# A change to a kernel

A Trainium2 kernel in raw Bass. Each change is traced through the code before it is run; then its result is given, and at the end why.

## The inputs

From the reference program:

~~~python
D_MODEL = 1024
BATCH = 1
SEQ = 512
DEPTH = 2
N_EVEN = (DEPTH + 1) // 2
N_ODD = DEPTH // 2
NSA_HEADS = 8
HEAD_DIM = 64
KV_GROUPS = 2
HEADS_PER_GROUP = NSA_HEADS // KV_GROUPS
N_BRANCH = 3
CMP_BLOCK = 32
CMP_STRIDE = 16
CMP_HIDDEN = 128
SEL_BLOCK = 64
SEL_TOPK = 8
WINDOW = 512
Q_BLOCK = 128
FORCE_BONUS = 1e4
NEG = -1e30
POOL_WIDTH = D_MODEL // 2
POOL_WINDOWS = (2, 4, 8, 16)
POOL_GROUPS = len(POOL_WINDOWS)
POOL_GROUP_DIM = POOL_WIDTH // POOL_GROUPS
NSA_WIDTH = NSA_HEADS * HEAD_DIM
KV_WIDTH = KV_GROUPS * HEAD_DIM
GATE_WIDTH = NSA_HEADS * N_BRANCH
IN_WIDTH = NSA_WIDTH + N_BRANCH * 2 * KV_WIDTH + GATE_WIDTH + POOL_WIDTH
MIX_WIDTH = NSA_WIDTH + POOL_WIDTH
CONV_WIDTH = 31
FFN_HIDDEN = -(-8 * D_MODEL // (3 * 256)) * 256
DEPTH_2 = 1
GLA_HEADS = 4
GLA_DK = 64
GLA_DV = 128
GLA_QK_DIM = GLA_HEADS * GLA_DK
GLA_V_DIM = GLA_HEADS * GLA_DV
GATE_RANK = 16
GATE_NORMALIZER = 16.0
CHUNK = 64
CONV_DIM = 512
CONV_WIDTH_2 = 3
IN_DIM = sum(IN_SPLITS)
def setup_inputs(seed=0):
    out = dict(first_inputs(seed))
    for name, value in second_inputs(seed + 1).items():
        if name != "x":
            out[name + "_2"] = value
    return out
def setup_inputs(seed=0):
    import zlib
    import numpy as np
    out = dict(_drawn_inputs(seed))
    spreads = {}
    factors = {'cmp_pos_k': 8.0,
     'conv_b_pw1': 3.768,
     'conv_ln_b': 4.489,
     'conv_b_pw2': 2.701,
     'b_gate_2': 3.8,
     'gn_g_2': 3.755,
     'ln3_g_2': 27.76}
    for name, (base, spread) in spreads.items():
        noise = np.random.default_rng([zlib.crc32(name.encode()), seed]).standard_normal(out[name].shape)
        drawn = base * np.exp(spread * noise) if base else spread * noise
        out[name] = __import__('jax').numpy.asarray(drawn.astype(out[name].dtype))
    for name, factor in factors.items():
        out[name] = (out[name] * factor).astype(out[name].dtype)
    return out
~~~

## The kernel

This version passes the check below. Parts that the changes do not touch are left out, as marked.

~~~python
from contextlib import ExitStack
import concourse.bass as bass
from concourse import mybir
F32 = mybir.dt.float32
F32R = mybir.dt.float32r
ALU = mybir.AluOpType
ACT = mybir.ActivationFunctionType
AXX = mybir.AxisListType.X
P = 128
S = 512
TB = S // P
D = 1024
KD = D // P
SLOT = 2048
# ... lines 15 to 21 left out
CONV = 31
# ... lines 23 to 26 left out
CH = 64
NCH = S // CH
GH, GDK, GDV = 4, 64, 128
LEVELS = (32, 16, 8, 4, 2, 1)
RANK, RANKS = 16, 32
PHASES = [
# ... lines 33 to 35 left out
    ("q2", 1, 2), ("glr", 1, 1), ("k2", 1, 2), ("v2", 2, 2), ("cb2", 2, 2), ("ccx", 4, 2), ("g2", 2, 2), ("mix2", 4, 2),
    ("up3", KF, 2), ("dn3", 16, 0.5), ("ple", 8, 2),
]
N0, T0, F0 = {}, {}, {}
_n = _t = _f = 0
for _name, _c, _per in PHASES:
    N0[_name], T0[_name], F0[_name] = _n, _t, _f
# ... lines 43 to 62 left out
BOTH = P + CONV * KD
class Chain:
    def __init__(self, eng, sem):
        self.eng, self.sem, self.base, self.j = eng, sem, 0, 0
    def link(self, ins, behind=0):
# ... lines 68 to 70 left out
    def loop(self, i, per, first=0):
        self.before = self.base + self.j
        self.base, self.j, self.per = i * per + (self.before - first * per), 0, per
# ... lines 74 to 78 left out
def program(nc, t):
    ctx = ExitStack()
    with ctx:
# ... lines 82 to 88 left out
        raw = sb("raw", [P, 2, SLOT])
        whi = sb("whi", [P, 2, SLOT], F32R)
        wlo = sb("wlo", [P, 2, SLOT], F32R)
        x = sb("x", [P, KD, S])
        act_hi = sb("act_hi", [P, KD, S], F32R)
        act_lo = sb("act_lo", [P, KD, S], F32R)
# ... lines 95 to 99 left out
        par = sb("par", [P, 4 * P])
# ... lines 101 to 103 left out
        t2 = sb("t2", [P, 2, S])
# ... lines 105 to 127 left out
             ("nmx", [P, 2, GR, TB], F32), ("sm", [P, 2, GR, TB], F32), ("rec", [P, GR, TB], F32),
             ("rg", [P, GR, TB], F32), ("cmx", [P, 32], F32), ("csm", [P, 32], F32),
         ])
        otmp = t2[:, 0].rearrange("p (g b d) -> p g b d", g=GR, b=TB)
        def flat(v):
            return v.rearrange("p k n -> p (k n)")
        def probs(p, g, qb):
            w = (qb + 1) * P
            if p % 2 == 0:
                return s_sb[:, g, OFF[qb]:OFF[qb] + w]
            return {3: sq[:, g], 2: vf[:, g, 0:w], 0: vf[:, g, 384:S], 1: sqacc[:, g * 256:(g + 1) * 256]}[qb]
        pts = [pt[:, :], flat(up[:, :, :])[:, 0:1280]]
        biases = [[biast[:, 0], biast[:, 1]], [wsum[:, 0, 0:S], wsum[:, 1, 0:S]]]
        gsig = t2[0:24, 0]
        cbias = s_sb[:, 1, 0:TB * 256].rearrange("p (b c) -> p b c", b=TB)
        c2 = acc[:, 0:2, :]
        cmpf = acc[:, 2:4, :].rearrange("p b c -> p (b c)")[:, 0:16 * 62].rearrange("p (k n) -> p k n", k=16)
        y_f = [t1[:, 0], t1[:, 1], t3[:, 0], t3[:, 1]]
        q_f, k_f = up[:, :, PPAD:], t2
        kvc = pc_t = pt[:, 0:2 * S].rearrange("p (j t) -> p j t", j=2)
        hid_hi, hid_lo = region([("hid_hi", [P, KF, S], F32R), ("hid_lo", [P, KF, S], F32R)])
        z, zc, mean, zsum, z_hi, z_lo, tap_hi, tap_lo, diag_hi, diag_lo, z0_hi, minus = region([
            ("z", [P, 2, CPAD + S], F32), ("zc", [P, KD, S], F32), ("mean", [P, S], F32), ("zsum", [P, S], F32),
            ("z_hi", [P, 2, CPAD + S], F32R), ("z_lo", [P, 2, CPAD + S], F32R),
            ("tap_hi", [P, CONV * KD], F32R), ("tap_lo", [P, CONV * KD], F32R),
            ("diag_hi", [P, 2, PELAST, P], F32R), ("diag_lo", [P, 2, PELAST, P], F32R),
            ("z0_hi", [P, S], F32R), ("minus", [P, P], F32R),
        ])
        (q2, k2, v2f, v2, gs, cbt, ccx, at, glr, wgu, la, la2, scan1, bc, qkd, glm, kdt, qe) = region([
            ("q2", [P, 2, S], F32), ("k2", [P, 2, S], F32), ("v2f", [P, GH, S], F32),
            ("v2", [P, TB, GH * GDV], F32), ("gs", [P, GH, S], F32), ("cbt", [P, 4, S], F32),
            ("ccx", [P, 2, 2 + S], F32), ("at", [P, GH, S], F32), ("glr", [P, S], F32), ("wgu", [P, 256], F32),
            ("la", [P, 2 * S], F32), ("la2", [P, 2 * S], F32), ("scan1", [P, 2 * S], F32),
            ("bc", [P, 2 * S], F32), ("qkd", [P, 2, 2 * S], F32), ("glm", [P, len(LEVELS), CH], F32),
# ... lines 162 to 167 stand in the diff
        state = qkd[:, :, :].rearrange("p c (n v) -> p c n v", v=GDV)
        pf_hi, pf_lo = region([("pf_hi", [P, 2, S], F32R), ("pf_lo", [P, 2, S], F32R)])
        ps = [ctx.enter_context(nc.psum_tensor(f"ps{i}", [P, S], F32)) for i in range(8)]
        silu = ps[4], ps[6]
        raw_full = [sem("raw_full0"), sem("raw_full1")]
        hi_done, split_done = sem("hi_done"), sem("split_done")
        panel_done, tile_done, bank_free = sem("panel_done"), sem("tile_done"), sem("bank_free")
        def bank(tile):
            return ps[tile % 4]
        block = ctx.enter_context(nc.Block())
        @block.sync
        def _(sp):
            def load(n, slot, halves):
                if not (isinstance(n, int) and n < 2):
                    sp.wait_ge(split_done, n - 1)
                for dst, src in halves:
                    sp.dma_start(dst, src).then_inc(raw_full[slot], 16)
            def slot8(s):
                return raw[:, s].rearrange("p (k j c) -> p k j c", k=KD, j=2)
            def cols256(w, c0, s):
                v = w.rearrange("(k p) n -> p k n", p=P)
                r = raw[:, s].rearrange("p (k c) -> p k c", k=KD)
                return [(r[:, 0:4, :], v[:, 0:4, c0]), (r[:, 4:8, :], v[:, 4:8, c0])]
            def pair(w, c0, c1, s):
                v = w.rearrange("(k p) n -> p k n", p=P)
                r = slot8(s)
                return [(r[:, :, 0, :], v[:, :, c0]), (r[:, :, 1, :], v[:, :, c1])]
            def straight(name, count, halves):
                for i in range(count):
                    n = N0[name] + i
                    load(n, n % 2, halves(i, n % 2))
            def looped(name, count, halves):
                with sp.Fori(0, count // 2) as i:
                    for j in range(2):
# ... lines 202 to 205 left out
            sp.dma_start(par[:, 0:P], t["par"][:, 0:P]).then_inc(sem("gains_in"), 16)
# ... lines 207 to 210 left out
            sp.dma_start(par[:, P:], t["par"][:, P:]).then_inc(sem("par_in"), 16)
# ... lines 212 to 217 left out
            for name in ("ck", "cv"):
                w1 = t["cmp_k_w1" if name == "ck" else "cmp_v_w1"][0].rearrange("(k p) n -> p k n", p=P)
                straight(name, 1, lambda i, s: [
                    (raw[:, s].rearrange("p (k c) -> p k c", c=P)[:, a:a + 8], w1[:, a:a + 8]) for a in (0, 8)])
            for j, name in enumerate(("kvs", "kvw")):
                straight(name, 1, lambda i, s: cols256(w, bass.ds(768 + 256 * j, 256), s))
            straight("pool", 1, lambda i, s: [
                (raw[:, s, 0:512].rearrange("p (g e) -> p g e", g=4)[:, a:a + 2],
                 t["pool_w"][0].rearrange("g c e -> c g e")[:, a:a + 2]) for a in (0, 2)])
            looped("mix", 4, lambda i, s: cols256(t["mix_w_out"][0], bass.ds(i * 256, 256), s))
            def ffn(up, dn, wg, wu, wd, off):
                looped(up, KF, lambda i, s: pair2(wg, bass.ds(i * 128, 128), wu, bass.ds(off + i * 128, 128), s))
                wdv = wd.rearrange("(h k p) n -> p h k n", p=P, h=2)
                r = [raw[:, s, 0:KHALF * P].rearrange("p (k c) -> p k c", k=KHALF) for s in range(2)]
# ... lines 232 to 248 left out
            straight("q2", 1, lambda i, s: cols256(w2, bass.ds(0, 256), s))
            straight("glr", 1, lambda i, s: [
                (raw[:, s, 0:KD * RANKS].rearrange("p (k c) -> p k c", c=RANKS)[:, a:a + 4],
                 w2.rearrange("(k p) n -> p k n", p=P)[:, a:a + 4, 1536:1536 + RANKS]) for a in (0, 4)])
# ... lines 253 to 259 left out
            def ple(i, s):
                r = raw[:, s, 0:1280].rearrange("p (k c) -> p k c", c=P)
# ... lines 262 to 269 left out
        def _(pool):
# ... lines 271 to 282 left out
            def biases_of(r):
                if r >= 2:
                    pool.wait_ge(sem("s_taken"), 3 * (2 * r - 2))
                for g in range(GR):
                    c = r + g * HPG
                    ins = pool.tensor_tensor(biases[r % 2][g], dist[:, :], slopes[:, c:c + 1].broadcast_to([P, S]),
# ... lines 289 to 292 left out
            for gi in range(4):
                pool.wait_ge(bank_free, T0["u"] + gi + 5)
                src, lo, w = up[:, gi], 0, 2 << gi
                for lev in range(gi + 1):
                    step = 1 << lev
                    lo += step
                    dst = wsum[:, lev % 2]
                    own.link(pool.tensor_tensor(dst[:, lo:], src[:, lo:], src[:, lo - step:PPAD + S - step], ALU.add))
# ... lines 301 to 309 left out
            own.link(pool.tensor_tensor(tap_lo[:, :], par[:, P:P + CONV * KD], tap_hi[:, :].bitcast(F32),
                                        ALU.subtract))
            pool.memset(zsum[:, :], 0.0).then_inc(sem("zsum_ready"), 1)
            def add_channels(i, m):
# ... lines 314 to 316 left out
                pool.tensor_tensor(zsum[:, :].unsqueeze(1), zsum[:, :].unsqueeze(1), zc[:, m:m + 1, :], ALU.add)\
# ... lines 318 to 321 left out
            def diagonals(m):
                j = m % 2
                n = N0["pw1"] + m + 1
                pool.wait_ge(hi_done, n + 1)
                pool.wait_ge(split_done, n)
                pool.tensor_tensor(wlo[:, n % 2], raw[:, n % 2], whi[:, n % 2].bitcast(F32), ALU.subtract)\
                    .then_inc(split_done, 1)
                pool.wait_ge(sem("conv_done"), m + 1)
                for src, dst in ((tap_hi, diag_hi), (tap_lo, diag_lo)):
                    count = petaps(m)
                    w = src[:, :].bitcast(F32).rearrange("p (t m) -> p t m", m=KD)[:, 0:count, m:m + 1]
                    ins = pool.tensor_tensor(dst[:, j, 0:count], ident[:, :].unsqueeze(1).broadcast_to([P, count, P]),
                                             w.broadcast_to([P, count, P]), ALU.mult)
# ... lines 335 to 338 left out
                if m == KD - 1:
                    pool.wait_ge(sem("ln_act"), 1 + 1)
                    pool.tensor_tensor(zc[:, 0:1, :], zc[:, 0:1, :], mean[:, :].unsqueeze(1), ALU.add)\
# ... lines 342 to 349 left out
            for k in range(OWN, KD):
                pool.tensor_tensor(zc[:, k:k + 1, :], zc[:, k:k + 1, :], mean[:, :].unsqueeze(1), ALU.subtract)\
                    .then_inc(sem("ln_pool"), 1)
            pool.wait_ge(bank_free, T0["q2"] + 4)
            pool.memset(wgu[:, :], 0.0).then_inc(sem("gla_set"), 1)
            pool.wait_ge(sem("gla_set"), 1)
            for g in range(P // RANKS):
                pool.dma_start(wgu[g * RANKS:g * RANKS + RANK, :], t["w_gate_up_2"][0]).then_inc(sem("gla_consts"), 16)
# ... lines 358 to 363 left out
            def distance(lev):
                m = LEVELS[lev] if lev < len(LEVELS) else CH // 2
                last = m - 1 if lev < len(LEVELS) else CH - 1
# ... lines 367 to 370 left out
                ends = b3[:, :, last:last + 1].broadcast_to([P, 2 * S // (2 * m), 2 * m])
# ... lines 372 to 374 left out
            def short_conv(k):
                pool.wait_ge(sem("ccx_ready"), k + 1)
                for tap in range(3):
                    col = COL["conv_w_2"] + tap * 4 + k
                    own.link(pool.tensor_tensor(t3[:, min(tap, 1)], ccx[:, k % 2, tap:tap + S],
                                                par[:, col:col + 1].broadcast_to([P, S]), ALU.mult))
# ... lines 381 to 395 left out
        def _(act):
            seq = Chain(act, sem("act_seq"))
            def hi(n, i=0, cols=SLOT):
                act.wait_ge(raw_full[n % 2], 32 * i + 32 * ((n + 1) // 2))
                if n >= 2:
                    act.wait_ge(panel_done, 2 * i + (n - 1))
                act.activation(whi[:, n % 2, 0:cols], raw[:, n % 2, 0:cols], ACT.Copy).then_inc(hi_done, 1)
# ... lines 403 to 408 left out
            def gain(q, k):
                return par[:, bass.ds(NORMS[q] + k, 1)]
# ... lines 411 to 421 left out
            for half in range(2):
                act.wait_ge(sem(f"w{half}_in"), 16)
                a = slice(half * SLOT // 2, (half + 1) * SLOT // 2)
                act.activation(whi[:, 0, a], raw[:, 0, a], ACT.Copy).then_inc(hi_done if half else sem("w0_hi"), 1)
                for k in range(4 * half, 4 * half + 4):
                    if k % 2 == 0:
                        act.wait_ge(sem(f"x{k // 2}_in"), 16)
                    cast(act_hi[:, k], x[:, k], f"xhi{MIX}", gain(MIX, k))
            hi(N0["q"] + 1)
# ... lines 431 to 433 left out
            hi(N0["q"] + 2)
# ... lines 435 to 439 left out
            hi(N0["kvc"] + 1)
            hi(N0["gate"] + 1)
            act.wait_ge(bank_free, T0["gate"] + 5)
            act.activation(gsig, t1[0:24, 0], ACT.Sigmoid).then_inc(sem("gate_sig"), 1)
            for i in range(2):
                hi(N0["u"] + i + 1)
            for j, name in enumerate(("ck", "cv")):
# ... lines 447 to 450 left out
                hi(N0[name] + 1)
# ... lines 452 to 458 left out
            hi(N0["kvs"] + 1)
# ... lines 460 to 462 left out
            hi(N0["kvw"] + 1)
# ... lines 464 to 483 left out
            for gi in range(4):
                act.wait_ge(sem("d_ready"), gi + 1)
                cast(act_hi[:, 4 + gi], up[:, gi, PPAD:], "d_hi")
            for g in range(GR):
                exps(0, g)
            for p in range(2 * HPG):
# ... lines 490 to 495 left out
                if p < 4:
                    act.wait_ge(bank_free, T0["pool"] + p + 5)
                    cast(act_hi[:, 4 + p], y_f[p], "y_hi")
            hi(N0["pool"] + 1)
            for k in range(4):
                act.wait_ge(sem("oT_ready"), k + 1)
                cast(act_hi[:, k], ps[4 + k][:, :], "o_hi")
            def late(q, name, use, ahead=0):
                for i in range(4):
                    if i >= ahead:
                        hi(N0[name] + i + 1)
                    for k in (2 * i, 2 * i + 1):
                        if k == KD - 1:
                            for kk in range(KD - 1):
                                act.wait_ge(sem("act_free"), 7 * use + kk + 1)
                                cast(act_hi[:, kk], x[:, kk], f"xhi{q}", gain(q, kk))
                        act.wait_ge(bank_free, T0[name] + k + 5)
                        if k == KD - 1:
                            act.wait_ge(panel_done, N0[name] + 4)
                            cast(act_hi[:, k], x[:, k], f"xhi{q}", gain(q, k))
                        square(q, k, x[:, k])
            late(FFN1, "mix", 0)
            def ffn(f, q, up_, dn, qn):
                hi(N0[up_] + 1)
                root(q)
                def hidden(i, j, more):
# ... lines 522 to 525 left out
                    if more:
                        hi(N0[up_] + j + 2, i)
# ... lines 528 to 532 left out
                with act.Fori(0, 2) as i:
                    for j in range(4):
                        for h in range(2):
                            hi(N0[dn] + 2 * j + h + 1, 4 * i)
                        act.wait_ge(bank_free, 4 * i + (T0[dn] + j + 5))
                        xk = x[:, bass.ds(4 * i + j, 1), :]
                        if qn == FINAL:
# ... lines 540 to 543 left out
                            cast(act_hi[:, bass.ds(4 * i + j, 1), :], xk, f"xhi{GLAIN}",
                                 par[:, bass.ds(4 * i + (BOTH + j), 1)])
                        else:
                            square(qn, 4 * i + j, xk, j)
                            cast(act_hi[:, bass.ds(4 * i + j, 1), :], xk, f"xhi{qn}", gain(qn, 4 * i + j))
# ... lines 549 to 551 left out
            cast(tap_hi[:, :], par[:, P:P + CONV * KD], "tap_hi")
            for m in range(KD):
                hi(N0["pw1"] + m + 1)
                b = COL["conv_b_pw1"] + 8 + m
                act.wait_ge(sem("glu_gate"), m + 1)
                act.activation(t3[:, m % 2], t2[:, m % 2], ACT.Sigmoid, bias=par[:, b:b + 1])\
                    .then_inc(sem("glu_sig"), 1)
                act.wait_ge(sem("z_ready"), m + 1)
                act.wait_ge(sem("conv_done"), m + 1)
                cast(z_hi[:, m % 2], z[:, m % 2], "z_hi")
                if m == 1:
                    act.wait_ge(sem("zc_ready"), 3)
                    cast(z0_hi[:, :], zc[:, 0], "ln_act")
                if m == KD - 1:
                    act.wait_ge(sem("ln_pe"), 1)
                    act.activation(mean[:, :], bank(T0["pw1"] + 12)[:, :], ACT.Copy).then_inc(sem("ln_act"), 1)
                    act.wait_ge(sem("ln_pool"), 1)
                    square(LN, KD - 3, zc[:, 0])
                if m >= 2:
                    act.wait_ge(sem("zc_ready"), m + 2)
                    square(LN, m - 2 if m < KD - 1 else KD - 2, zc[:, m - 1])
            hi(N0["pw2"] + 1)
            act.activation(spare, eps5[:, :], ACT.Sqrt)
            act.wait_ge(sem("zc_ready"), KD + 2)
            square(LN, KD - 1, zc[:, KD - 1])
            act.wait_ge(sem("ln_pe"), 2 + 1)
            act.activation(mean[:, :], ps[4][:, :], ACT.Copy).then_inc(sem("ln_act"), 1)
            act.wait_ge(sem("ln_dve"), 1 + 1)
            act.activation(tok_rstd, tok_rstd, ACT.Sqrt, bias=eps5[:, :]).then_inc(sem("std_ready"), 1)
            seq.link(act.activation(spare, eps5[:, :], ACT.Silu))
            for k in range(KD):
                act.wait_ge(sem("ln_scaled"), k + 1)
                if k >= 2:
                    act.wait_ge(sem("zlo"), k - 1)
                seq.link(act.activation(silu[k % 2][:, :], t1[:, k % 2], ACT.Silu,
                                        scale=par[:, COL["conv_ln_g"] + k:COL["conv_ln_g"] + k + 1],
                                        bias=par[:, COL["conv_ln_b"] + k:COL["conv_ln_b"] + k + 1]))
# ... lines 589 to 595 stand in the diff
            act.wait_ge(sem("second_sum"), 1)
            act.activation(tok_rstd, tok_sum, ACT.Sqrt, bias=eps6[:, :], scale=1.0 / D).then_inc(sem("std_ready"), 1)
            def decay(lev):
                act.wait_ge(sem("dd_ready"), lev + 1)
                if lev:
                    act.wait_ge(sem("kd_ready"), lev)
                seq.link(act.activation(ex[:, :], dd[:, :], ACT.Abs))
                act.activation(ex[:, :], ex[:, :], ACT.Exp, scale=-1.0).then_inc(sem("ex_ready"), 1)
            hi(N0["glr"] + 1)
            hi(N0["k2"] + 1)
            act.wait_ge(sem("logit_ready"), 2)
            seq.link(act.activation(la2[:, :], la[:, :], ACT.Abs))
            seq.link(act.activation(la2[:, :], la2[:, :], ACT.Exp, scale=-1.0))
            act.activation(la2[:, :], la2[:, :], ACT.Ln, bias=1.0).then_inc(sem("softplus_ready"), 1)
            for i in range(2):
                hi(N0["v2"] + i + 1)
            decay(0)
            for i in range(2):
                hi(N0["cb2"] + i + 1)
                decay(1 + i)
            for i in range(3):
                hi(N0["ccx"] + i + 1)
                decay(3 + i)
            hi(N0["ccx"] + 4)
            act.wait_ge(sem("dd_ready"), len(LEVELS) + 1)
            act.wait_ge(sem("kd_ready"), len(LEVELS))
            act.activation(ex[:, :], dd[:, :], ACT.Exp).then_inc(sem("ex_ready"), 1)
            act.activation(la2[:, :], bc[:, :], ACT.Exp).then_inc(sem("ebc_ready"), 1)
            def gate_tile(k):
                act.wait_ge(bank_free, T0["g2"] + k + 5)
                act.activation(gs[:, k], gs[:, k], ACT.Silu).then_inc(sem("gs_ready"), 1)
            hi(N0["g2"] + 1)
            gate_tile(0)
            gate_tile(1)
            hi(N0["g2"] + 2)
# ... lines 631 to 638 left out
            for k in range(4):
                act.wait_ge(sem("yc_ready"), k + 1)
                cast(act_hi[:, 4 + k], cbt[:, k], "yc_hi")
            for h in range(GH):
                act.wait_ge(sem("go_out"), h + 1)
                cast(act_hi[:, h], t1[:, h % 2], "go_hi")
# ... lines 645 to 650 left out
            hi(N0["ple"] + 1, cols=10 * P)
            root(PLE)
            def ple(i, j, more):
                act.wait_ge(bank_free, 4 * i + (T0["ple"] + 2 * j + 5))
                act.activation(t3[:, j], t1[:, j], ACT.Sigmoid).then_inc(sem("ple_sig"), 1)
                if more:
                    hi(N0["ple"] + j + 2, i, cols=10 * P)
# ... lines 658 to 666 left out
        def _(pe):
# ... lines 668 to 671 left out
            def slot(n, k, width=256, c0=0):
                a = slice(k * width + c0, k * width + c0 + P)
                return whi[:, n % 2, a], wlo[:, n % 2, a]
            def act_k(k):
                return act_hi[:, k], act_lo[:, k]
            def tile(T, i4, lhs, rhs, ks, sig, start=True, stop=True, act_wait=None, last=True):
                if start:
                    pe.wait_ge(bank_free, i4 + (T + 1))
                for k in ks:
                    if act_wait:
                        pe.wait_ge(*(act_wait(k) if callable(act_wait) else (sem(act_wait), k + 1)))
                    ins = mm3(bank(T)[:, :], lhs(k), rhs(k), start and k == ks[0], stop and k == ks[-1])
                if last:
                    ins.then_inc(sig, 1)
            def panel2(name, j, i=0, lhs=None, act_wait=None, after=None, ks=range(KD)):
                n, T = N0[name] + j, T0[name] + 2 * j
                pe.wait_ge(split_done, 2 * i + (n + 1))
                for c in range(2):
                    f = lhs(n, c) if lhs else (lambda k: slot(n, k, 256, c * P))
                    tile(T + c, 4 * i, f, act_k, ks, panel_done if c else tile_done,
# ... lines 692 to 694 left out
            def first_panel(name, act_wait, mid=None):
                n, T = N0[name], T0[name]
                pe.wait_ge(split_done, n + 1)
                pe.wait_ge(bank_free, T + 2)
                for k in range(KD):
# ... lines 700 to 702 left out
                    for c in range(2):
                        ins = mm3(bank(T + c)[:, :], slot(n, k, 256, c * P), act_k(k), k == 0, k == KD - 1)
                        if k == KD - 1:
                            ins.then_inc(panel_done if c else tile_done, 1)
            def last_panel(name):
                n, T = N0[name] + 3, T0[name] + 6
                pe.wait_ge(split_done, n + 1)
                tile(T, 0, lambda k: slot(n, k), act_k, range(KD), tile_done)
                pe.wait_ge(bank_free, T + 2)
                for k in range(KD):
                    mm3(bank(T + 1)[:, :], slot(n, k, 256, P), act_k(k), k == 0, k == KD - 1)\
# ... lines 714 to 722 left out
            def repeat_rstd(count, src=tok_rstd, dst=5):
                pe.wait_ge(sem("tok_inv"), count)
                for b in range(TB):
                    ins = pe.matmul(ps[dst][:, b * P:(b + 1) * P], src[:, b:b + 1].broadcast_to([P, P]),
# ... lines 727 to 730 left out
            tile(T0["q"], 0, lambda k: slot(0, k), act_k, range(4), tile_done, stop=False, act_wait=f"act{MIX}",
                 last=False)
            pe.wait_ge(split_done, 1)
# ... lines 734 to 738 left out
            pe.wait_ge(split_done, n + 1)
# ... lines 740 to 747 left out
            for j, name in enumerate(("ck", "cv")):
                n, T = N0[name], T0[name]
                pe.wait_ge(split_done, n + 1)
                pe.wait_ge(sem("cmp_lo"), j + 1)
                pe.wait_ge(bank_free, T + 1)
                for k in range(16):
                    ins = mm3(bank(T)[:, 0:62], slot(n, k, P), (cmp_hi[:, k], cmp_lo[:, k]), k == 0, k == 15)
# ... lines 755 to 795 left out
            def scores(p, blocks, sig):
# ... lines 797 to 805 left out
                ins.then_inc(sem(sig), 1)
# ... lines 807 to 839 left out
            def pool_groups(gs):
                pe.wait_ge(split_done, n + 1)
# ... lines 842 to 874 left out
            def ffn(f, q, up_, dn):
# ... lines 876 to 880 left out
                n, T = N0[dn], T0[dn]
                with pe.Fori(0, 2) as i:
                    for j in range(4):
                        for h in range(2):
                            m = n + 2 * j + h
                            pe.wait_ge(split_done, 8 * i + (m + 1))
                            pe.wait_ge(sem("hidden_lo"), KF * f + KHALF * (h + 1))
                            tile(T + j, 4 * i, lambda k: slot(m, k, P),
# ... lines 889 to 910 left out
            pe.matmul(bank(T0["pw1"] + 12)[:, :], minus[:, :], z0_hi[:, :], start=True, stop=True)\
# ... lines 912 to 919 left out
            offsets = bank(T0["pw1"] + 13)
            pe.wait_ge(sem("zsum_ready"), KD)
            add_tokens(offsets, zsum, True)
            pe.wait_ge(sem("sq_added"), 8 * LN + 7)
            add_tokens(ps[5], sqacc, True)
            pe.wait_ge(sem("zc_ready"), KD + 2)
            add_tokens(offsets, zc[:, KD - 1]).then_inc(sem("ln_pe"), 1)
            pe.wait_ge(sem("sq_ready"), 8 * LN + 8)
            add_tokens(ps[5], sq[:, (KD - 1) % 2]).then_inc(sem("sq_added"), 1)
            pe.wait_ge(sem("ln_dve"), 1)
            for out in (ps[4], bank(T0["pw1"] + 12)):
                for b in range(TB):
                    ins = pe.matmul(out[:, b * P:(b + 1) * P], tok_first[:, b:b + 1].broadcast_to([P, P]), ident[:, :],
                                    start=True, stop=True)
                ins.then_inc(sem("ln_pe"), 1)
            repeat_rstd(1, tok_rstd, 7)
            first_panel("pw2", "zlo")
            panel2("pw2", 1)
            panel2("pw2", 0, 1)
            last_panel("pw2")
            ffn(1, FFN2, "up2", "dn2")
            n, T = N0["q2"], T0["q2"]
            pe.wait_ge(split_done, n + 1)
            tile(T, 0, lambda k: slot(n, k), act_k, range(KD), tile_done, act_wait=f"act{GLAIN}")
            pe.wait_ge(sem("sq_added"), 8 * GLAIN + 8)
            for c, part in enumerate((sqacc, rstd)):
                for b in range(TB):
                    ins = pe.matmul(ps[4][:, c * TB + b:c * TB + b + 1], part[:, b * P:(b + 1) * P], ones[:, 0:1],
                                    start=True, stop=True)
            ins.then_inc(sem("sumsq"), 2)
            tile(T + 1, 0, lambda k: slot(n, k, 256, P), act_k, range(KD), panel_done)
            repeat_rstd(3)
            repeat_rstd(3, tok_first, 6)
            n, T = N0["glr"], T0["glr"]
# ... lines 954 to 966 stand in the diff
            tile(T, 0, lambda k: slot(n, k), act_k, range(KD), tile_done)
            pe.wait_ge(bank_free, T0["glr"] + 5)
            pe.wait_ge(sem("gla_consts"), 16 * (1 + groups))
            for c in range(2):
                pe.matmul(ps[4 + c][:, :], wgu[:, c * P:(c + 1) * P], glr[:, :], start=True, stop=True)\
                    .then_inc(sem("logit_mm"), 1)
            tile(T + 1, 0, lambda k: slot(n, k, 256, P), act_k, range(KD), panel_done)
            def values(half):
                if half:
                    pe.wait_ge(sem("v2_copied"), 2)
                else:
                    pe.wait_ge(bank_free, T0["v2"] + 8)
                    pe.wait_ge(sem("logit_ready"), 2)
                for w in (2 * half, 2 * half + 1):
                    for h in range(GH):
                        ins = pe.transpose(ps[4 + w % 2][:, h * P:(h + 1) * P], v2f[:, h, w * P:(w + 1) * P],
                                           ident[:, :])
                    ins.then_inc(sem("v2T_ready"), 1)
            def head(h):
                return slice((h % 2) * GDK, (h % 2 + 1) * GDK), h // 2, (h % 2) * 2 + h // 2
            def self_scores(c):
                pe.wait_ge(sem("v2_copied"), TB)
                if c:
                    pe.wait_ge(sem("self_added"), 2)
                for w in range(TB):
                    for half in range(2):
                        part = head(2 * c + half)[0]
                        ins = pe.matmul(ps[4 + half][:, w * P:(w + 1) * P], k2[part, c, w * P:(w + 1) * P],
                                        q2[part, c, w * P:(w + 1) * P], start=True, stop=True)
                        if w == TB - 1:
                            ins.then_inc(sem("self_scores"), 1)
            def level(lev):
                m = LEVELS[lev]
                pe.wait_ge(sem("kd_ready"), lev + 1)
# ... lines 1001 to 1070 left out
            for h in range(GH):
                for b in range(TB):
                    c = h * TB + b
                    ins = pe.matmul(ps[4 + (h + 1) % 4][:, b * P:(b + 1) * P],
                                    head_rstd[:, c:c + 1].broadcast_to([P, P]), ident[:, :], start=True, stop=True)
# ... lines 1076 to 1082 left out
            def ple(i, j, **kw):
                n, T = N0["ple"] + j, T0["ple"] + 2 * j
                pe.wait_ge(split_done, 2 * i + (n + 1))
                tile(T, 4 * i, lambda k: slot(n, k, P), act_k, range(KD), tile_done, act_wait=kw.get("act_wait"))
# ... lines 1087 to 1089 left out
                tile(T + 1, 4 * i, lambda k: slot(n, KD + k, P), lambda k: (pf_hi[:, k], pf_lo[:, k]), range(2),
# ... lines 1091 to 1099 left out
        def _(ve):
            seq = Chain(ve, sem("dve_seq"))
            def lo(n, i=0, cols=SLOT):
                ve.wait_ge(hi_done, 2 * i + (n + 1))
                a = slice(0, cols)
                ve.tensor_tensor(wlo[:, n % 2, a], raw[:, n % 2, a], whi[:, n % 2, a].bitcast(F32), ALU.subtract)\
                    .then_inc(split_done, 1)
            def first(name, j, i=0):
                ve.wait_ge(tile_done, 2 * i + (F0[name] + j + 1))
                return bank(T0[name] + 2 * j)
            def second(name, j, i=0):
                ve.wait_ge(panel_done, 2 * i + (N0[name] + j + 1))
                return bank(T0[name] + 2 * j + 1)
# ... lines 1113 to 1120 left out
            def gain(q, k):
                return par[:, bass.ds(NORMS[q] + k, 1)]
            def low(dst, src, high, wait, count, sig, scale=None):
                ve.wait_ge(sem(wait), count)
                if scale is None:
                    ve.tensor_tensor(dst, src, high.bitcast(F32), ALU.subtract).then_inc(sem(sig), 1)
                else:
                    ve.scalar_tensor_tensor(out=dst, in0=src, scalar=scale, in1=high.bitcast(F32), op0=ALU.mult,
                                            op1=ALU.subtract).then_inc(sem(sig), 1)
            def low_norm(q, k):
                low(act_lo[:, k], x[:, k], act_hi[:, k], f"xhi{q}", k + 1, f"act{q}", gain(q, k))
# ... lines 1132 to 1135 left out
            def inv_tokens(q, count):
# ... lines 1137 to 1140 left out
                if q == FINAL:
                    lo(N0["glr"] + 1)
# ... lines 1143 to 1146 left out
            ve.memset(t2[:, :, :], 0.0)
# ... lines 1148 to 1150 left out
            for half in range(2):
                a = slice(half * SLOT // 2, (half + 1) * SLOT // 2)
                ve.wait_ge(hi_done if half else sem("w0_hi"), 1)
                ve.tensor_tensor(wlo[:, 0, a], raw[:, 0, a], whi[:, 0, a].bitcast(F32), ALU.subtract)\
                    .then_inc(split_done if half else sem("w0_lo"), 1)
# ... lines 1156 to 1159 left out
            lo(N0["q"] + 1)
            for k in range(KD):
                add_square(MIX, k)
            lo(N0["q"] + 2)
            ve.wait_ge(sem("par_in"), 16)
            for i in range(2):
                if i == 0:
                    inv(MIX)
                for c in range(2):
                    src = (second if c else first)("q", i)
# ... lines 1170 to 1173 left out
            lo(N0["kvc"] + 1)
            for j in range(2):
                src = (second if j else first)("kvc", 0)
# ... lines 1177 to 1184 left out
            def blocks(j):
                pos = par[:, COL["cmp_pos_v" if j else "cmp_pos_k"]:][:, 0:16]
                for g in range(GR):
                    for h in range(2):
                        src = c2[:, g, 16 * h:16 * h + 16 * NCMP].rearrange("p (n l b) -> p l n b", l=8, b=2)[:, :, :, 0]
                        ins = ve.tensor_tensor(cmpf[:, 8 * h:8 * h + 8, g * NCMP:(g + 1) * NCMP], src,
                                               pos[:, 8 * h:8 * h + 8].unsqueeze(2).broadcast_to([P, 8, NCMP]),
# ... lines 1192 to 1195 left out
            lo(N0["gate"] + 1)
            ve.wait_ge(panel_done, N0["gate"] + 1)
            scaled(t1[0:24, 0], bank(T0["gate"]), slice(0, 24))
            lo(N0["u"] + 1)
            ve.wait_ge(sem("att_zero"), 3)
            ve.wait_ge(sem("q_lo"), 4)
            for c in range(2):
                scaled(up[:, c, PPAD:], (second if c else first)("u", 0))
            ve.wait_ge(sem("gT_ready"), 1)
            seq.link(ve.tensor_copy(g_tm[:, :, :].rearrange("p b c -> p (b c)"), ps[7][:, 0:TB * 24]))
            lo(N0["u"] + 2)
            for c in range(2):
                scaled(up[:, 2 + c, PPAD:], (second if c else first)("u", 1))
# ... lines 1209 to 1211 left out
            for j, name in enumerate(("ck", "cv")):
                if j:
                    low(cmp_lo[:, :, :], cmpf[:, :, :], cmp_hi[:, :, :], "cmp_hi", 2, "cmp_lo")
                lo(N0[name] + 1)
                ve.wait_ge(panel_done, N0[name] + 1)
                ve.tensor_copy(t1[:, j, 0:62], bank(T0[name])[:, 0:62]).then_inc(bank_free, 1)
# ... lines 1218 to 1229 left out
            lo(N0["kvs"] + 1)
            scaled(k_f[:, 0], first("kvs", 0))
# ... lines 1232 to 1240 left out
            def over(v):
                return v.unsqueeze(2).broadcast_to([P, 32, NCP])
# ... lines 1243 to 1253 left out
            for b in range(TB):
                pb = s_sb[:, 0, b * 256:(b + 1) * 256].rearrange("p (h n) -> p h n", n=NCP)
                ins = ve.tensor_tensor(pb, pb, cvalid[:, b, :].unsqueeze(1).broadcast_to([P, 8, NCP]), ALU.mult)
            ins.then_inc(sem("cmp_dve"), 1)
            lo(N0["kvw"] + 1)
            scaled(k_f[:, 1], first("kvw", 0))
# ... lines 1260 to 1305 left out
            def scale_out(p):
# ... lines 1307 to 1309 left out
                ve.tensor_tensor(otmp, ps[7][:, :].rearrange("p (g b d) -> p g b d", g=GR, b=TB),
                                 rg[:, :, :].unsqueeze(3).broadcast_to([P, GR, TB, DH]), ALU.mult)\
# ... lines 1312 to 1319 left out
            def pooled(gi):
                ve.wait_ge(*((sem("pooled"), gi + 1) if gi < 3 else (panel_done, N0["pool"] + 1)))
                ve.tensor_scalar(y_f[gi], ps[4 + gi][:, :],
                                 par[:, COL["pool_scale"] + gi:COL["pool_scale"] + gi + 1], None, ALU.mult)\
                    .then_inc(bank_free, 1)
            for gi in range(4):
                low(act_lo[:, 4 + gi], up[:, gi, PPAD:], act_hi[:, 4 + gi], "d_hi", gi + 1, "d_lo")
# ... lines 1327 to 1333 left out
            for p in range(pairs):
# ... lines 1335 to 1347 left out
                if p < 4:
                    low(act_lo[:, 4 + p], y_f[p], act_hi[:, 4 + p], "y_hi", p + 1, "y_lo")
# ... lines 1350 to 1352 left out
            lo(N0["pool"] + 1)
            for k in range(4):
                low(act_lo[:, k], ps[4 + k][:, :], act_hi[:, k], "o_hi", k + 1, "o_lo")
            def late(q, name, bias=None, ahead=0):
                for i in range(4):
                    if i >= ahead:
                        lo(N0[name] + i + 1)
                    for c in range(2):
                        k = 2 * i + c
                        src = (second if c else first)(name, i)
                        if bias is None:
                            ve.tensor_tensor(x[:, k], x[:, k], src[:, :], ALU.add).then_inc(bank_free, 1)
                        else:
                            ve.scalar_tensor_tensor(out=x[:, k], in0=src[:, :], scalar=par[:, bias + k:bias + k + 1],
# ... lines 1367 to 1375 left out
            def ffn(f, q, up_, dn, qn):
                lo(N0[up_] + 1)
                inv(q)
                def hidden(i, j, more):
                    scaled(t1[:, j], first(up_, j, i))
                    scaled(t2[:, j], second(up_, j, i))
                    ve.wait_ge(sem("silu_ready"), 2 * i + (KF * f + j + 1))
                    ve.wait_ge(bank_free, 4 * i + (T0[up_] + 2 * j + 6))
                    ve.tensor_tensor(t1[:, j], t2[:, j], t3[:, j], ALU.mult).then_inc(sem("hidden_set"), 1)
# ... lines 1385 to 1388 left out
                    if more:
                        lo(N0[up_] + j + 2, i)
# ... lines 1391 to 1395 left out
                if qn == FINAL:
                    ve.wait_ge(sem("hidden_lo"), KF * (f + 1))
                    ve.tensor_tensor(par[:, BOTH:BOTH + KD], par[:, NORMS[FINAL]:NORMS[FINAL] + KD],
                                     par[:, NORMS[GLAIN]:NORMS[GLAIN] + KD], ALU.mult)
                    seq.link(ve.memset(rstd[:, :], 0.0))
                with ve.Fori(0, 2) as i:
                    for j in range(4):
                        lo(N0[dn] + 2 * j + 1, 4 * i)
                        lo(N0[dn] + 2 * j + 2, 4 * i)
# ... lines 1405 to 1407 left out
                        ve.tensor_tensor(xk, xk, bank(T0[dn] + j)[:, :], ALU.add).then_inc(bank_free, 1)
                        kk = bass.ds(k, 1)
                        if qn == FINAL:
# ... lines 1411 to 1415 left out
                            low(act_lo[:, kk, :], xk, act_hi[:, kk, :], f"xhi{GLAIN}", k + 1, f"act{GLAIN}",
                                par[:, bass.ds(BOTH + k, 1)])
                        else:
                            add_square(qn, k, j)
                            low(act_lo[:, kk, :], xk, act_hi[:, kk, :], f"xhi{qn}", k + 1, f"act{qn}", gain(qn, k))
# ... lines 1421 to 1426 left out
            def gate_and_value(m):
                value, gate = first("pw1", m), bank(T0["pw1"] + 2 * m + 1)
                ve.tensor_tensor(value[:, :], value[:, :], rstd[:, :], ALU.mult).then_inc(sem("glu_value"), 1)
                ve.wait_ge(panel_done, N0["pw1"] + m + 1)
                ve.tensor_tensor(t2[:, m % 2], gate[:, :], rstd[:, :], ALU.mult).then_inc(sem("glu_gate"), 1)
            def glu(m):
                value, b = bank(T0["pw1"] + 2 * m), COL["conv_b_pw1"] + m
                ve.wait_ge(sem("glu_value"), m + 1)
                ve.wait_ge(sem("glu_sig"), m + 1)
                ve.scalar_tensor_tensor(out=z[:, m % 2, CPAD:], in0=value[:, :], scalar=par[:, b:b + 1],
                                        in1=t3[:, m % 2], op0=ALU.add, op1=ALU.mult).then_inc(sem("z_ready"), 1)
                ve.wait_ge(sem("z_ready"), m + 1)
            def taps(m, which):
                j, start = m % 2, petaps(m)
                for tap in which:
                    zt, c, total = z[:, j, tap:tap + S], P + tap * KD + m, sums[(tap - start) % 2]
                    w = par[:, c:c + 1]
                    if tap == start:
                        b = COL["conv_b_dw"] + m
                        ve.tensor_scalar(total[:, :], zt, w, par[:, b:b + 1], ALU.mult, ALU.add).then_inc(bank_free, 2)
# ... lines 1447 to 1461 left out
            for m in range(KD):
# ... lines 1463 to 1466 left out
                taps(m, range(middle, late_taps))
                if m < KD - 1:
                    gate_and_value(m + 1)
                taps(m, range(late_taps, CONV))
                last = sums[(CONV - 1 - petaps(m)) % 2]
                seq.link(ve.tensor_tensor(t1[:, m % 2], last[:, :], t1[:, m % 2], ALU.add))
            combine(KD - 1)
            offsets, spread = bank(T0["pw1"] + 13), bank(T0["pw1"] + 12)
            ve.wait_ge(sem("ln_pe"), 1 + 1)
            ve.tensor_scalar(tok_first, offsets[:, 0:TB], 1.0 / D, None, ALU.mult).then_inc(sem("ln_dve"), 1)
            ve.wait_ge(sem("ln_dve"), 1)
            seq.link(ve.tensor_tensor(tok_sum, tok_first, tok_first, ALU.mult))
            ve.wait_ge(sem("sq_added"), 8 * LN + 8)
            ve.scalar_tensor_tensor(out=tok_rstd, in0=ps[5][:, 0:TB], scalar=1.0 / D, in1=tok_sum, op0=ALU.mult,
                                    op1=ALU.subtract).then_inc(sem("ln_dve"), 1)
            ve.wait_ge(sem("ln_pe"), 2 + 2)
            for k in range(2):
                ins = ve.tensor_tensor(zc[:, k], zc[:, k], spread[:, :], ALU.subtract)
            seq.link(ins)
            ve.wait_ge(sem("std_ready"), LN + 1)
            ve.reciprocal(tok_rstd, tok_rstd).then_inc(sem("tok_inv"), 1)
            seq.link(ve.tensor_tensor(zc[:, 2], zc[:, 2], spread[:, :], ALU.subtract))
            ve.wait_ge(sem("rstd_repeated"), 1)
            for k in range(KD + 1):
                if k < KD:
                    if k >= 2:
                        ve.wait_ge(sem("zhi"), k - 1)
                    if k >= OWN:
                        ve.wait_ge(sem("ln_pool"), 1 + k - OWN + 1)
                    ve.tensor_tensor(t1[:, k % 2], zc[:, k], ps[7][:, :], ALU.mult).then_inc(sem("ln_scaled"), 1)
                if k:
                    low(act_lo[:, k - 1], silu[(k - 1) % 2][:, :], act_hi[:, k - 1], "zhi", k, "zlo")
            ve.memset(sqacc[:, :], 0.0)
# ... lines 1500 to 1506 stand in the diff
            ve.tensor_tensor(tok_sum, tok_sum, tok_first, ALU.mult).then_inc(sem("second_sum"), 1)
            ve.memset(sqacc[:, :], 0.0)
            ve.wait_ge(sem("std_ready"), GLAIN + 1)
            seq.link(ve.reciprocal(tok_rstd, tok_rstd))
            ve.tensor_tensor(tok_rstd, tok_rstd, tok_first, ALU.mult).then_inc(sem("tok_inv"), 2)
            ve.wait_ge(sem("rstd_repeated"), 2)
            seq.link(ve.tensor_copy(rstd[:, :], ps[5][:, :]))
            def normed(ks):
                ve.wait_ge(sem("rstd_repeated"), 3)
                for k in ks:
                    ve.scalar_tensor_tensor(out=x[:, k], in0=x[:, k], scalar=gain(FINAL, k), in1=ps[6][:, :],
                                            op0=ALU.mult, op1=ALU.mult)
            def query_or_key(dst, name, factor):
                for c in range(2):
                    src = (second if c else first)(name, 0)
                    ve.scalar_tensor_tensor(out=dst[:, c], in0=src[:, :], scalar=factor, in1=rstd[:, :],
                                            op0=ALU.mult, op1=ALU.mult).then_inc(bank_free, 1)
            lo(N0["glr"] + 1)
            query_or_key(q2, "q2", GDK ** -0.5)
            ve.wait_ge(panel_done, N0["glr"] + 1)
            scaled(glr[:, :], bank(T0["glr"]))
            normed(range(4))
            lo(N0["k2"] + 1)
            for c in range(2):
                ve.wait_ge(sem("logit_mm"), c + 1)
                ve.tensor_scalar(la[:, c * S:(c + 1) * S], ps[4 + c][:, :],
                                 par[:, COL["b_gate_2"] + c:COL["b_gate_2"] + c + 1], None, ALU.add)\
                    .then_inc(sem("logit_ready"), 1)
            query_or_key(k2, "k2", 1.0)
            lo(N0["v2"] + 1)
            normed(range(4, KD))
            scaled(v2f[:, 0], first("v2", 0))
            ve.wait_ge(sem("gla_set"), 4)
# ... lines 1540 to 1545 left out
            q2f, k2f = (v[:, :, :].rearrange("p c t -> p (c t)") for v in (q2, k2))
# ... lines 1547 to 1552 left out
            def add_level(lev):
                m = LEVELS[lev]
                for h in range(2):
                    ve.wait_ge(sem("lev_scores"), 2 * lev + h + 1)
                    tmp = t1[:, h, :]
                    seq.link(ve.tensor_tensor(tmp.rearrange("p (a c) -> p a c", c=CH),
                                              ps[6 + h][:, :].rearrange("p (a c) -> p a c", c=CH),
                                              glm[:, lev, :].unsqueeze(1).broadcast_to([P, 2 * TB, CH]), ALU.mult))
# ... lines 1561 to 1565 left out
            def add_self(c):
                for half in range(2):
                    ve.wait_ge(sem("self_scores"), 2 * c + half + 1)
                    tmp, dst = t1[:, half, :], at[:, 2 * half + c]
                    seq.link(ve.tensor_tensor(tmp.rearrange("p (w t) -> p w t", w=TB),
                                              ps[4 + half][:, :].rearrange("p (w t) -> p w t", w=TB),
                                              ident[:, :].unsqueeze(1).broadcast_to([P, TB, P]), ALU.mult))
# ... lines 1573 to 1594 left out
            lo(N0["v2"] + 2)
            scaled(v2f[:, 2], first("v2", 1))
# ... lines 1597 to 1599 left out
            for i in range(2):
# ... lines 1601 to 1603 left out
                lo(N0["cb2"] + i + 1)
                scaled(cbt[:, 2 * i], first("cb2", i))
# ... lines 1606 to 1608 left out
            for i in range(4):
# ... lines 1610 to 1612 left out
                lo(N0["ccx"] + i + 1)
                scaled(t2[:, 0], first("ccx", i))
# ... lines 1615 to 1621 left out
                scaled(t2[:, 1], second("ccx", i))
# ... lines 1623 to 1625 left out
                ve.tensor_tensor(ccx[:, i % 2, 2:], t2[:, 0], t2[:, 1], ALU.mult).then_inc(sem("ccx_ready"), 1)
# ... lines 1627 to 1630 left out
            lo(N0["g2"] + 1)
            scaled(gs[:, 0], first("g2", 0))
# ... lines 1633 to 1637 left out
            lo(N0["g2"] + 2)
            scaled(gs[:, 2], first("g2", 1))
# ... lines 1640 to 1645 left out
            for k in range(4):
                low(act_lo[:, 4 + k], cbt[:, k], act_hi[:, 4 + k], "yc_hi", k + 1, "yc_lo")
            for h in range(GH):
# ... lines 1649 to 1653 left out
                ve.scalar_tensor_tensor(out=t1[:, h % 2], in0=gla_o[:, h],
                                        scalar=par[:, COL["gn_g_2"]:COL["gn_g_2"] + 1],
                                        in1=gs[:, h], op0=ALU.mult, op1=ALU.mult).then_inc(sem("go_out"), 1)
                if h:
                    low(act_lo[:, h - 1], t1[:, (h - 1) % 2], act_hi[:, h - 1], "go_hi", h, "go_lo")
            low(act_lo[:, GH - 1], t1[:, (GH - 1) % 2], act_hi[:, GH - 1], "go_hi", GH, "go_lo")
# ... lines 1660 to 1664 left out
            lo(N0["ple"] + 1, cols=10 * P)
            inv(PLE)
            def ple(i, j, more):
                scaled(t1[:, j], first("ple", j, i))
                src = second("ple", j, i)
                ve.wait_ge(sem("ple_sig"), 2 * i + (j + 1))
                ve.tensor_tensor(t2[:, j], src[:, :], t3[:, j], ALU.mult).then_inc(bank_free, 1)
                ve.wait_ge(bank_free, 4 * i + (T0["ple"] + 2 * j + 6))
                xk = x[:, bass.ds(2 * i + j, 1), :]
                ve.tensor_tensor(xk, xk, t2[:, j], ALU.add).then_inc(sem("ple_x"), 1)
                if more:
                    lo(N0["ple"] + j + 2, i, cols=10 * P)
# ... lines 1677 to 1686 left out
_CONSTS = ["par", "ident", "dist", "slopes", "cbias", "cvalid", "pinv", "glm"]
# ... lines 1688 to 1690 left out
def constants():
# ... lines 1692 to 1706 left out
    return {
        "ident": np.eye(P, dtype=f),
        "dist": np.where(d >= 0, d, 1e30).astype(f),
        "slopes": np.broadcast_to(-slope, (P, NH)).astype(f),
        "cbias": cb.reshape(P, TB, 256).astype(f),
        "cvalid": valid.astype(f),
        "pinv": np.broadcast_to(1.0 / np.arange(1, PPAD + 1), (P, PPAD)).astype(f),
        "glm": glm,
    }
def columns(inputs):
    import numpy as np
    rows = np.zeros((4 * P, P), np.float32)
    def put(first, a):
        a = np.asarray(a).reshape(-1, P)
        rows[first:first + len(a)] = a
# ... lines 1722 to 1725 left out
    return rows.T
# ... lines 1727 to 1733 left out
def kernel(**inputs):
# ... lines 1735 to 1739 left out
    consts = {**constants(), "par": columns(inputs)}
# ... lines 1741 to 1748 left out
~~~

## The check

Each version is built for the chip and then run in the instruction-level simulator with its race detector on. The run must end, and the outputs must be finite and agree with the reference within bounds. A version can fail by a data race, a semaphore race, a deadlock, NaN or inf, wrong values, a read of memory that it has not written, or a refusal by the build. The simulator fills memory that was never written with NaN and refuses most reads of bytes that still belong to an earlier tile.

## Change 1, to the kernel above

~~~diff
--- before.py
+++ after.py
@@ -162,6 +162,7 @@
             ("kdt", [P, TB, 2, P], F32), ("qe", [P, 2 * S], F32),
         ])
         dd, ex, gla_o = la, scan1, v2f
+        wgl = t2[:, 0, 0:KD * RANKS].rearrange("p (k c) -> p k c", c=RANKS)
         head_rstd = wtap[:, 0, 0:GH * TB]
         osq = [sq[:, 0], sq[:, 1], dd[:, 0:S], dd[:, S:]]
         qd, kd = qkd[:, 0], qkd[:, 1]
@@ -589,7 +590,6 @@
                 cast(act_hi[:, k], silu[k % 2][:, :], "zhi")
             late(FFN2, "pw2", 1, 1)
             ffn(1, FFN2, "up2", "dn2", FINAL)
-            hi(N0["q2"] + 1, cols=KD * RANKS)
             act.wait_ge(sem("sumsq"), FINAL)
             act.activation(tok_first, ps[4][:, 0:TB], ACT.Sqrt, bias=eps6[:, :], scale=1.0 / D)\
                 .then_inc(sem("std_ready"), 1)
@@ -954,13 +954,10 @@
             pe.wait_ge(split_done, n + 1)
             pe.wait_ge(bank_free, T + 1)
             groups = P // RANKS
-            for k0 in range(0, KD, groups):
-                for w, a, first, last in ((whi, act_hi, True, False), (whi, act_lo, False, False),
-                                          (wlo, act_hi, False, True)):
-                    for g in range(groups):
-                        c = (k0 + g) * RANKS
-                        ins = pe.matmul(bank(T)[g * RANKS:(g + 1) * RANKS, :], w[:, n % 2, c:c + RANKS].bitcast(F32),
-                                        a[:, k0 + g].bitcast(F32), start=first and k0 == 0, stop=last and k0 == KD - groups)
+            for k in range(KD):
+                g = k % groups
+                ins = pe.matmul(bank(T)[g * RANKS:(g + 1) * RANKS, :], wgl[:, k], x[:, k], start=k < groups,
+                                stop=k >= KD - groups)
             ins.then_inc(panel_done, 1)
             n, T = N0["k2"], T0["k2"]
             pe.wait_ge(split_done, n + 1)
@@ -1500,7 +1497,13 @@
             lo(N0["pw2"] + 1)
             late(FFN2, "pw2", COL["conv_b_pw2"], 1)
             ffn(1, FFN2, "up2", "dn2", FINAL)
-            lo(N0["q2"] + 1, cols=KD * RANKS)
+            n = N0["glr"]
+            ve.wait_ge(raw_full[n % 2], 32 * (n // 2 + 1))
+            ve.wait_ge(hi_done, n)
+            rank_w = raw[:, n % 2, 0:KD * RANKS].rearrange("p (k c) -> p k c", c=RANKS)
+            for a, sig in ((0, hi_done), (4, split_done)):
+                both = par[:, BOTH + a:BOTH + a + 4].unsqueeze(2).broadcast_to([P, 4, RANKS])
+                ve.tensor_tensor(wgl[:, a:a + 4], rank_w[:, a:a + 4], both, ALU.mult).then_inc(sig, 1)
             ve.wait_ge(sem("std_ready"), FINAL + 1)
             seq.link(ve.reciprocal(tok_first, tok_first))
             seq.link(ve.tensor_tensor(tok_sum, ps[4][:, TB:2 * TB], tok_first, ALU.mult))
~~~

### Trace

1. Hunks in order.
 - Region hunk: new view `wgl`, the first 256 columns of `t2[:, 0]`, shape [128, 8, 32]; no allocation.
 - ACT hunk: `hi(N0["q2"] + 1, cols=KD * RANKS)` goes, with its `raw_full` wait, its `panel_done` wait, its write of `whi` and its `hi_done` increment.
 - PE hunk: the three-product loop over `whi`/`wlo`/`act_hi`/`act_lo` becomes eight fp32 matmuls of `wgl[:, k]` by `x[:, k]` into `bank(T)`.
 - DVE hunk: `lo(N0["q2"] + 1, ...)` goes; two waits, and two multiplies of `raw[:, n % 2]` by `par[:, BOTH...]` into `wgl`, the first incrementing `hi_done`, the second `split_done`.

2. PE arithmetic. `g = k % groups` with `groups = 4`: k=0 writes partitions 0..31 with start, k=3 writes 96..127 with start, k=4 returns to 0..31 without start and with stop, k=7 ends 96..127. Each quadrant has one opening and one adding matmul. The Trainium skill's PSUM page puts the cleared bits per bank and quadrant, so the start of g=1 does not disturb g=0. Output starts 0, 32, 64, 96 are legal column tiles, and 512 fp32 fill one bank.

3. Is the value the same? Formerly `act_hi + act_lo` equals `x` times `par[BOTH + k]`, from the GLAIN cast and `low` calls. Now that gain sits in the weight: `both = par[:, BOTH + a:BOTH + a + 4]`, with a = 0 and 4, gives k = 0..7. It is per partition and per k, matching contraction over partitions. `scaled(glr...)` still applies the token factor. Algebra holds.

4. Does anything alter `x` before PE reads it? `normed(range(4))` writes x[:, 0..3], but only after `ve.wait_ge(panel_done, N0["glr"] + 1)`, which the last new matmul increments. The writes of `x` in the dn2 loop precede the new DVE multiplies in the DVE queue, and PE waits `split_done, n + 1`, so they are ordered. The gains at BOTH were written in the `qn == FINAL` branch before that loop.

5. Is `t2[:, 0]` free? The ffn's `hidden` uses it earlier on DVE; the next printed write is `scaled(t2[:, 0], first("ccx", i))`, well after `panel_done` of glr. The view holds 256 fp32 columns inside 512. Operands are in SBUF, fp32, with a stride-0 broadcast on an input: legal.

6. Two engines now increment `hi_done`. DVE waits `hi_done >= n` before its increment, so all earlier ACT ones have landed. ACT's next one, `hi(N0["glr"] + 1)`, sits behind `act.wait_ge(sem("second_sum"), 1)`, an increment from a DVE instruction later in the FIFO than both multiplies. The sequence n, n+1, n+2 is kept. The `panel_done` wait guarded the slot of `whi` and, through `hi_done`, that of `wlo`; neither is written for this panel any longer.

7. Now the new wait: `ve.wait_ge(raw_full[n % 2], 32 * (n // 2 + 1))`. The old one, from `hi`, was `32 * ((n + 1) // 2)`. For odd n, say 1: new 32, old 32. For even n, say 2: new 64, old 32. The two agree only for odd n, so is n odd here?

8. Why the old formula leaves out one even load: panel 0 is awaited through `sem(f"w{half}_in")`, two semaphores of its own, and `hi` of panel 2 asks for 32 on `raw_full[0]`. Each `load` adds 2 × 16 = 32. So slot 0 counts panels 2, 4, 6, ...; slot 1 counts 1, 3, 5, .... After even panel n the semaphore holds 32 · n/2.

9. `N0["glr"]`. The early rows of PHASES are left out, so the counts come from the uses. q has 2 (`for i in range(2)` around `("q", i)`), kvc 1, gate 1, u 2, ck 1, cv 1, kvs 1, kvw 1, pool 1 (`straight(..., 1, ...)`): 11. The chain of `hi(name + 1)` calls confirms that these follow each other. Then mix 4 gives 15; up is KF = 2816/128 = 22, giving 37; dn 16 (two trips of four j and two h) gives 53; pw1 8 gives 61; pw2 4 gives 65; up2 22 gives 87; dn2 16 gives 103. So q2 is panel 103 and glr is panel 104. Even without exact totals, every phase from mix to dn2 has an even count, so parity is 11 + 1, even.

10. Numbers for n = 104. Slot 0. Loads counted there through panel 104: panels 2, 4, ..., 104, which is 52 loads, value 1664. The old wait was 32 · (105 // 2) = 1664, exactly met. The new wait is 32 · (52 + 1) = 1696, one load more.

11. Can another load supply it? The next one in slot 0 is panel 106 (k2 is 105, v2 starts at 106). SP executes `sp.wait_ge(split_done, n - 1)` = 105 before issuing it. `split_done` stands at 104 once panels 0..103 are split. The 105th increment is the second multiply of this very hunk, behind the 1696 wait in the DVE queue. Pool's increments of `split_done` belong to pw1 and pw2 panel 0, already counted. So DVE waits for SP's load and SP waits for DVE's increment.

12. The rest of the machine: PE stops at `pe.wait_ge(split_done, n + 1)` = 105 for glr, ACT at `second_sum` after its first square root, both fed by DVE. Nobody else raises `raw_full[0]` in the printed lines. The omitted SP lines before the loop could not add 32 without making `hi` of panel 2 pass early in the working version.

13. Weighing. Arithmetic, bank rules, `x` lifetime and increment order close. The miscounted even slot in the `raw_full` wait does not, and it blocks on every schedule before any of the new data is produced. The small doubt is an unseen PHASES entry that would shift parity, but the chained prefetch calls leave no room for one. The forecast is a hang at DVE's wait for 1696.

Verdict before the run: it deadlocks (chance of passing: 4 in 100).

### Result

The version deadlocked.

~~~text
DeadlockException: Deadlock detected!
simulate(): machine quiescent with 39 timeline(s) still parked — deadlock:
  core 0 I-1866: parked on SemWait { wait: SyncWait { sync_type: semaphore, id: 186, ant_name: Some("second_sum"), wait_mode: sem_ge_imm, wait_value: Some(1), wait_reg: None }, receive_overhead_ns: 8 }
  core 0 I-342: parked on SemWait { wait: SyncWait { sync_type: semaphore, id: 103, ant_name: Some("split_done"), wait_mode: sem_ge_imm, wait_value: Some(105), wait_reg: None }, receive_overhead_ns: 0 }
  core 0 I-5984: parked on SemWait { wait: SyncWait { sync_type: semaphore, id: 222, ant_name: Some("tok_inv"), wait_mode: sem_ge_imm, wait_value: Some(3), wait_reg: None }, receive_overhead_ns: 29 }
[cut]
~~~

## Trying a fix

Steps 7 to 11 found it: SP is the likely waiter on `split_done` 105, with DVE short of load 1696 on `raw_full[0]`; `second_sum` 1 is ACT. Step 12 misplaces PE, whose wait is `tok_inv` 3. The message is cut before any DVE line.

~~~diff
--- before.py
+++ after.py
@@ -1499,5 +1499,5 @@
             ffn(1, FFN2, "up2", "dn2", FINAL)
             n = N0["glr"]
-            ve.wait_ge(raw_full[n % 2], 32 * (n // 2 + 1))
+            ve.wait_ge(raw_full[n % 2], 32 * ((n + 1) // 2))
             ve.wait_ge(hi_done, n)
             rank_w = raw[:, n % 2, 0:KD * RANKS].rearrange("p (k c) -> p k c", c=RANKS)
~~~

For panel 104 the wait becomes 1664, which the loads already issued reach. The next load of slot 0 needs `split_done` 105, so it follows both multiplies, and the increment of `hi_done` to 105 stays between those of ACT. What remains is a second fault hidden by the hang: a left-out use of `t2[:, 0]` before glr is consumed, or a wrong layout of `wgl`. The printed lines show neither, so a pass is likely. Chance of passing: 88 in 100.

The patched version passed the check.

The patched version passed, so the wait of 1664 is met and the hang is gone. The run also met no fault in the new `wgl` multiplies and matmuls; it was not run on a chip. The patch cures the fault: DVE still waits for both halves of the load of panel 104. No part of the change is given up and no order is added beyond that needed. The printed lines show no other place to mend.

## Why change 1 failed

The rule is the code's own count: `raw_full[0]` leaves out panel 0, which `act.wait_ge(sem(f"w{half}_in"), 16)` awaits on its own semaphores. Outside the loops the right wait is therefore `32 * ((n + 1) // 2)` for either parity. Before the change this panel was awaited only through `hi` on ACT, which uses that formula. A chip would hang too, since the cycle lies in the program's waits (not run).

The trace in hindsight. The forecast was right, by the real cause. Steps 7 to 11 decided it, and they recount correctly. Step 12 is false in "PE stops at `pe.wait_ge(split_done, n + 1)` = 105 for glr", as the try says: `repeat_rstd(3)` comes first in PE's queue. The cycle is unaffected. Step 9 rebuilt the left-out PHASES rows from their uses; the message's 105 fits n = 104. Step 12's remark on omitted SP lines is an inference, and the pass of the patched version agrees with it.

To carry over. When a wait on a double-buffered load is copied to another engine with a new formula, evaluate it for the actual panel number and parity, counting any load signalled on a different semaphore. If it asks for one load more, check whether that load waits for work behind the new wait.
